# A change to a kernel

A Trainium2 kernel in Tile. Each change is traced through the code before it is run; then its result is given, and at the end why.

## The inputs

From the reference program:

~~~python
D_MODEL = 1024
BATCH = 1
SEQ = 2048
DEPTH = 1
D_MIX = D_MODEL
ATT_HEADS = 8
HEAD_DIM = 64
D_ATT = ATT_HEADS * HEAD_DIM
D_CONV = D_MIX - D_ATT
DILATED_PATTERNS = ((128, 1), (512, 4), (2048, 16))
ROPE_THETA = 500000.0
ROT_DIM = HEAD_DIM // 4
CONV_WIDTH = 31
N_MEM = 256
XATT_HEADS = 4
XATT_HEAD_DIM = D_MODEL // XATT_HEADS
D_FF = 4 * D_MODEL
D_IN = 3 * D_ATT + 2 * D_CONV
EPS = 1e-6
NEG_INF = -1e30
kernel_name = "hybrid_dilated_swa_conformer_encoder"
_drawn_inputs = setup_inputs
def setup_inputs(seed: int = 0) -> dict:
    key = jax.random.key(seed)
    ks = jax.random.split(key, 20)
    f32 = jnp.float32
    def w(k, shape, fan_in):
        return jax.random.normal(k, shape, f32) * (fan_in ** -0.5)
    def gain(k, shape):
        return 1.0 + 0.02 * jax.random.normal(k, shape, f32)
    return {
        "x": jax.random.normal(ks[0], (BATCH, SEQ, D_MODEL), f32),
        "mem": jax.random.normal(ks[1], (BATCH, N_MEM, D_MODEL), f32),
        "norm_mix_g": gain(ks[2], (DEPTH, D_MODEL)),
        "w_in": w(ks[3], (DEPTH, D_MODEL, D_IN), D_MODEL),
        "conv_w": w(ks[4], (DEPTH, CONV_WIDTH, D_CONV), CONV_WIDTH),
        "conv_b": 0.02 * jax.random.normal(ks[5], (DEPTH, D_CONV), f32),
        "conv_ln_g": gain(ks[6], (DEPTH, D_CONV)),
        "conv_ln_b": 0.02 * jax.random.normal(ks[7], (DEPTH, D_CONV), f32),
        "w_out": w(ks[8], (DEPTH, D_MIX, D_MODEL), D_MIX),
        "norm_x_g": gain(ks[9], (DEPTH, D_MODEL)),
        "norm_mem_g": gain(ks[10], (DEPTH, D_MODEL)),
        "w_xq": w(ks[11], (DEPTH, D_MODEL, D_MODEL), D_MODEL),
        "w_xk": w(ks[12], (DEPTH, D_MODEL, D_MODEL), D_MODEL),
        "w_xv": w(ks[13], (DEPTH, D_MODEL, D_MODEL), D_MODEL),
        "w_xo": w(ks[14], (DEPTH, D_MODEL, D_MODEL), D_MODEL),
        "norm_mlp_g": gain(ks[15], (DEPTH, D_MODEL)),
        "w_up": w(ks[16], (DEPTH, D_MODEL, D_FF), D_MODEL),
        "w_down": w(ks[17], (DEPTH, D_FF, D_MODEL), D_FF),
        "norm_final_g": gain(ks[18], (D_MODEL,)),
    }
def setup_inputs(seed=0):
    import zlib
    import numpy as np
    out = dict(_drawn_inputs(seed))
    spreads = {}
    factors = {'norm_mix_g': 5.658,
     'conv_b': 3.518,
     'conv_ln_g': 5.356,
     'conv_ln_b': 6.51,
     'norm_x_g': 8.0,
     'norm_mem_g': 8.0,
     'norm_mlp_g': 9.89,
     'norm_final_g': 8.463}
    for name, (base, spread) in spreads.items():
        noise = np.random.default_rng([zlib.crc32(name.encode()), seed]).standard_normal(out[name].shape)
        drawn = base * np.exp(spread * noise) if base else spread * noise
        out[name] = __import__('jax').numpy.asarray(drawn.astype(out[name].dtype))
    for name, factor in factors.items():
        out[name] = (out[name] * factor).astype(out[name].dtype)
    return out
~~~

## The kernel

This version passes the check below. Parts that the changes do not touch are left out, as marked.

~~~python
import math
from contextlib import ExitStack
from itertools import chain, islice
import numpy as np
import concourse.bass as bass
from concourse import mybir
from concourse.masks import make_identity
F32 = mybir.dt.float32
F32R = mybir.dt.float32r
F16 = mybir.dt.float16
BF16 = mybir.dt.bfloat16
I32 = mybir.dt.int32
AF = mybir.ActivationFunctionType
ALU = mybir.AluOpType
AX = mybir.AxisListType
PSUM = bass.MemoryType.PSUM
DRAM = bass.MemoryType.DRAM
P = 128
S = 2048
D = 1024
H = 8
HD = 64
DATT = 512
DCONV = 512
CW = 31
NMEM = 256
XH = 4
DFF = 4096
EPS = 1e-6
BIG = 1e30
KC = D // P
NG = S // 512
PADI = 16
ROW = 66
VW = 130
VR = 8 * VW
GV = {"mix": 0, "x": 8, "mlp": 16, "final": 24, "conv_b": 32, "ln_g": 36, "ln_b": 40}
def f(ap):
    return ap.bitcast(F32)
def hybrid_layer(ctx, tc, A, out):
    nc = tc.nc
    ACT, DVE, POOL, PE = nc.scalar, nc.vector, nc.gpsimd, nc.tensor
    def pool(name, space=None, stack=ctx, side="left"):
        kw = {"reuse_waits": "tile", "side": side} if space is None else {"space": space}
        return stack.enter_context(tc.tile_pool(name=name, bufs=1, **kw))
    def dma(o, i, q=None):
        (q or nc.sync).dma_start(o, i)
    dr = pool("dram", DRAM)
    top = pool("top", side="right")
    top.tile([P, 296], F32, name="tpad")
# ... lines 51 to 54 left out
    def ps(kind, name, shape=(P, 512), dtype=F32):
        if isinstance(banks[kind], str):
            kind = banks[kind]
        n = turn.get(kind, 0)
        turn[kind] = n + 1
        return psp.tile(list(shape), dtype, tag=f"bank{banks[kind][n % len(banks[kind])]}", name=name)
    last = {}
    def after(stack, *names):
        for nm in names:
            if nm in last:
                stack.enter_context(tc.issue_after(last[nm].ins))
    def pinned(gen, *names):
        while True:
            with ExitStack() as st:
                after(st, *names)
                if next(gen, st) is st:
                    return
            yield
    def weave(main, *sides):
        due = [0.0] * len(sides)
        for _ in main:
            for i, (side, rate) in enumerate(sides):
                due[i] += rate
                while due[i] >= 1:
                    due[i] -= 1
                    next(side, None)
    def drain(*gens):
        for g in gens:
            for _ in g:
                pass
    kscr = dr.tile([2, HD, H, 16, 160], F32R, name="kscr")
    qscr = dr.tile([2, HD, H, S], F32R, name="qscr")
    qfar = dr.tile([2, HD, H, 16, P], F32R, name="qfar")
    vtok = dr.tile([H // 2, 256 + S + 256, 2 * VW], F16, name="vtok")
    uscr = [dr.tile([P, 2080], F32, name=f"uscr{c}") for c in range(4)]
    xscr = [dr.tile([P, S], F32, name=f"xscr{k}") for k in range(KC)]
    cscr = [dr.tile([P, S], F32, name=f"cscr{c}") for c in range(4)]
    oscr = [dr.tile([S, 2 * ROW], F32, name=f"oscr{p}_1") for p in range(4)]
    ofar = [dr.tile([2, S, ROW], F32, name=f"oscr{p}_2") for p in range(4)]
    cath = [dr.tile([P, S], F32R, name=f"cath{k}") for k in range(KC)]
    catl = [dr.tile([P, S], F32R, name=f"catl{k}") for k in range(KC)]
    ascr = dr.tile([XH // 2, P, KC, 2 * NMEM], F32, name="ascr")
    bscr = dr.tile([KC, P, KC, P], F32, name="bscr")
    dscr = dr.tile([7, 4, P, 4, 256], F32, name="dscr")
    ident = cst.tile([P, P], F32, name="ident")
    make_identity(nc, ident)
    ones = cst.tile([P, 4], F32, name="ones")
    DVE.memset(ones, 1.0)
    zero = cst.tile([P, 64], F32, name="zero")
    DVE.memset(zero, 0.0)
    mhalf = cst.tile([P, 1], F32, name="mhalf")
    DVE.memset(mhalf, -0.5)
    gv = cst.tile([P, 64], F32, name="gv")
    gm = cst.tile([P, 8], F32, name="gm")
    vinv = cst.tile([P, 4], F32, name="vinv")
    vmul = cst.tile([P, 4], F32, name="vmul")
    cw = cst.tile([P, 4, 32], F32, name="cw")
    rmem = cst.tile([P, 4], F32, name="rmem")
    cst.tile([P, 56], F32, name="cpad")
    lin = ExitStack()
    def setup0():
        mvec = t2("mvec", F32, (8, P))
        dma(mvec, A["norm_mem_g"][0].rearrange("(k p) -> k p", p=P))
        pm = ps("c", "pmvec")
        PE.transpose(pm[:, 0:8], mvec, ident[0:8, 0:8])
        ACT.copy(gm, pm[:, 0:8])
    def setup():
# ... lines 122 to 124 left out
        for nm, key in (("norm_mix_g", "mix"), ("norm_x_g", "x"), ("norm_mlp_g", "mlp"),
                        ("conv_b", "conv_b"), ("conv_ln_g", "ln_g"), ("conv_ln_b", "ln_b")):
            v = A[nm][0].rearrange("(k p) -> k p", p=P)
            dma(vecs[GV[key]:GV[key] + v.shape[0], :], v)
        dma(vecs[GV["final"]:GV["final"] + 8, :], A["norm_final_g"].rearrange("(k p) -> k p", p=P))
        dma(cwn[0:CW, :], A["conv_w"][0])
        pv = ps("c", "pvec")
# ... lines 132 to 136 left out
    def gain(key, k):
        if key == "mem":
            return gm[:, k:k + 1]
        c = GV[key] + k
        return gv[:, c:c + 1]
    def rstd_col(dst, ss_ps, n, stat):
        v = stat.tile([P, 8], F32, tag="st_v", name="st_v", bufs=2)
        t = stat.tile([P, 8], F32, tag="st_t", name="st_t", bufs=2)
        DVE.tensor_scalar(v[:, :n], ss_ps, 1.0 / D, EPS, op0=ALU.mult, op1=ALU.add)
        newton_rsqrt(dst, v[:, :n], t[:, :n])
    def newton_rsqrt(dst, v, t):
        POOL.tensor_tensor(dst, v, mhalf.to_broadcast([P, v.shape[1]]), op=ALU.pow)
        DVE.tensor_tensor(t, dst, dst, op=ALU.mult)
        DVE.scalar_tensor_tensor(t, t, -0.5, v, op0=ALU.mult, op1=ALU.mult)
        DVE.scalar_tensor_tensor(dst, t, 1.5, dst, op0=ALU.add, op1=ALU.mult)
    def bcast_rows(dst_ps, col, n):
        for j in range(n):
            PE.transpose(dst_ps[:, j * P:(j + 1) * P], col[:, j:j + 1].to_broadcast([P, P]), ident)
    def wsplit2(wp, raw, name, bufs=2, shape=(P, 8, P), lo_eng=None):
        hi = wp.tile(list(shape), F32R, tag="whi", name=f"whi_{name}", bufs=bufs)
        lo = wp.tile(list(shape), F32R, tag="wlo", name=f"wlo_{name}", bufs=bufs)
        ACT.copy(hi, raw)
        (lo_eng or DVE).tensor_tensor(lo, raw, f(hi), op=ALU.subtract)
        return hi, lo
    def wcols(w, c0, n=P, rows=None):
        v = w.rearrange("(k p) m -> p k m", p=P)
        return v[:, :, c0:c0 + n] if rows is None else v[:, rows[0]:rows[1], c0:c0 + n]
    def mm3(o, lh, ll, rh, rl, first, end, more=False):
        PE.matmul(o, lh, rh, start=first, stop=False, skip_group_check=more)
        PE.matmul(o, lh, rl, start=False, stop=False, skip_group_check=more)
        last["pe"] = PE.matmul(o, ll, rh, start=False, stop=end, skip_group_check=more)
    w_in, w_out = A["w_in"][0], A["w_out"][0]
    w_xq, w_xk, w_xv, w_xo = (A[n][0] for n in ("w_xq", "w_xk", "w_xv", "w_xo"))
    w_up, w_down = A["w_up"][0], A["w_down"][0]
    def conv_load(c, n, alloc):
        u = alloc("u", (P, 542), f"cu{c}_{n}")
        dma(u, uscr[c][:, 512 * n:512 * n + 542])
        return u
    def conv_unit(c, n, alloc, u):
        acc = alloc("acc", (P, 512), f"cacc{c}_{n}")
        DVE.tensor_scalar(acc, u[:, 0:512], cw[:, c, 0:1], gain("conv_b", c), op0=ALU.mult, op1=ALU.add)
        for t in range(1, CW):
            DVE.scalar_tensor_tensor(acc, u[:, t:t + 512], cw[:, c, t:t + 1], acc, op0=ALU.mult, op1=ALU.add)
            if t % 4 == 0:
                yield
        dma(cscr[c][:, 512 * n:512 * (n + 1)], acc)
        yield
# ... lines 184 to 190 left out
        sm = alloc("sum", F32, f"lsum{n}")
        q = alloc("q", F32, f"lq{n}")
        col = [alloc(f"col{i}", F32, f"lcol{n}{i}", (P, 4)) for i in range(3)]
        def colsum(key):
            pc = ps("c", f"lps{n}{key}")
            for j in range(4):
                last["pe"] = PE.matmul(pc[:, j:j + 1], sm[:, j * P:(j + 1) * P], ones[:, 0:1], start=True, stop=True)
            return pc[:, 0:4]
        DVE.tensor_tensor(sm, cs[0], cs[1], op=ALU.add)
        DVE.tensor_tensor(sm, sm, cs[2], op=ALU.add)
        DVE.tensor_tensor(sm, sm, cs[3], op=ALU.add)
# ... lines 202 to 236 left out
    wp = pool("weights")
# ... lines 238 to 240 left out
    XH_ = {}
    XL_ = {}
    def xpool(part, i, n, name, shape=(P, 2, 512), dtype=F32R):
        return xna[n].tile(list(shape), dtype, tag=f"x{part}{i}", name=name)
    def xtiles(n):
        for i in range(KC // 2):
            for part, dst in (("h", XH_), ("l", XL_)):
                t = xpool(part, i, n, f"x{part}{i}_{n}")
                dst[2 * i, n], dst[2 * i + 1, n] = t[:, 0], t[:, 1]
    def load_nat(sp, src, name, bufs=10):
        t = [sp.tile([P, 512], F32, tag="nat", name=f"{name}_{e}", bufs=bufs) for e in range(2)]
        for e in range(2):
            dma(t[e], src[:, 512 * e:512 * e + 512])
        return t
    def nat_cols(t, k):
        return t[k // 4][:, (k % 4) * P:(k % 4 + 1) * P]
    def sumsq(sp, t, ss, j, n):
        for e in range(2):
            q = sp.tile([P, 512], BF16, tag="junk", name="junk", bufs=1)
            ACT.activation(q, t[e], AF.Square, accum_out=ss[:, n * e + j:n * e + j + 1])
    def rstd_nat(sp, nat, name):
        n = len(nat)
        ss = sp.tile([P, 8], F32, tag="ss", name=f"ss{name}", bufs=2)
        for j in range(n):
            sumsq(sp, nat[j], ss, j, n)
        r = sp.tile([P, 4], F32, tag="rs", name=f"rs{name}", bufs=2)
        DVE.tensor_tensor(ss[:, 0:n], ss[:, 0:n], ss[:, n:2 * n], op=ALU.add)
        rstd_col(r[:, 0:n], ss[:, 0:n], n, sp)
        return r
    def xprep(sp, n):
# ... lines 271 to 275 left out
        rbs = sp.tile([P, 512], F32, tag="rbs", name=f"rbs{n}", bufs=1)
        ACT.copy(rbs, rb)
        yield
        for k in range(KC):
# ... lines 280 to 282 left out
            xt = sp.tile([P, 512], F32, tag="xt", name=f"xts{n}_{k}", bufs=2)
            DVE.tensor_copy(xt, pt)
            dma(xscr[k][:, 512 * n:512 * (n + 1)], xt)
            xv = sp.tile([P, 512], F32, tag="xv", name=f"xv{n}_{k}", bufs=2)
# ... lines 287 to 290 left out
    def t2(name, dtype=F32, shape=(P, 512)):
        return lp.tile(list(shape), dtype, tag="t2", name=name, bufs=8)
    def memory(sp):
# ... lines 294 to 311 left out
        rbm = sp.tile([P, 2, NMEM], F32, tag="rbm", name="rbm")
# ... lines 313 to 316 left out
        def wtiles(name, shape=(P, 8, P)):
            i = cnt[0] % 4
            cnt[0] += 1
            if i < 2:
                return [wp.tile(list(shape), dt, tag=t, name=f"m{t}_{name}", bufs=2)
                        for t, dt in (("raw", F32), ("whi", F32R), ("wlo", F32R))]
            return [xpool(q, j, 2, f"m{q}{j}_{name}", shape, dt)
                    for q, j, dt in (("h", i - 2, F32), ("h", i, F32R), ("l", i, F32R))]
        def split(src, name, shape=(P, 8, P)):
            raw, hi, lo = wtiles(name, shape)
            dma(raw, src)
            ACT.copy(hi, raw)
            DVE.tensor_tensor(lo, raw, f(hi), op=ALU.subtract)
            return hi, lo
        def proj(w, name, th, tl):
            for j in range(KC):
                wh, wl = split(wcols(w, j * P), f"{name}{j}")
                pt = ps("mm", f"p{name}{j}")[:, 0:256]
                for k in range(KC):
                    mm3(pt, wh[:, k, :], wl[:, k, :], mh[k // 4][:, k % 4, :], ml[k // 4][:, k % 4, :],
                        k == 0, k == KC - 1)
                hv, lv = th[j // 4][:, j % 4, :], tl[j // 4][:, j % 4, :]
                ACT.copy(hv, pt)
                DVE.tensor_tensor(lv, pt, f(hv), op=ALU.subtract)
                yield
        def ttiles(name):
            return [[xpool(q, 2 + i, 3, f"t{q}{name}{i}", (P, 4, NMEM)) for i in range(2)] for q in "hl"]
# ... lines 344 to 395 left out
    def run(gens, steps):
        live = list(zip(gens, steps))
        while live:
            for g in list(live):
                for _ in range(g[1]):
                    if next(g[0], live) is live:
                        live.remove(g)
                        break
    def linear(wh, wl, n):
        pt = ps("mm", "lin")
        drain(linear_steps(pt, wh, wl, n))
        return pt
    def linear_steps(pt, wh, wl, n):
        for k in range(KC):
            mm3(pt, wh[:, k, :], wl[:, k, :], XH_[k, n], XL_[k, n], k == 0, k == KC - 1)
            if k < KC - 1:
                yield
    def pipeline(*units):
        next(units[0])
        next(units[0])
        if len(units) > 1:
            next(units[1])
        for i, u in enumerate(units):
            if i + 1 < len(units):
                next(units[i + 1])
            if i + 2 < len(units):
                next(units[i + 2])
            yield from u
    def glu(c, ns, fine=False):
        sig = {}
        def unit(x, c0):
            raw = wp.tile([P, 8, P], F32, tag="raw", name=f"raw_{x}{c}{ns[0]}", bufs=2)
# ... lines 428 to 445 left out
    def vscale():
        for pr in range(4):
# ... lines 448 to 457 left out
            with ExitStack() as st:
# ... lines 459 to 462 left out
                v = top.tile([P, 4], F32, tag="vs", name=f"vs{pr}", bufs=2)
# ... lines 464 to 470 left out
    def lin_v(g, ns):
        raws = []
        for e in range(2):
            raws.append(wp.tile([P, 8, P], F32, tag="raw", name=f"raw_v{g}{e}", bufs=2))
            dma(raws[e], wcols(w_in, 2 * DATT + 256 * g + P * e))
        yield
        wh = lbv.tile([P, 8, 256], F32R, tag="wvh", name=f"wvh{g}{ns[0]}")
        wl = lbv.tile([P, 8, 256], F32R, tag="wvl", name=f"wvl{g}{ns[0]}")
        for e, raw in enumerate(raws):
# ... lines 480 to 488 left out
        for t in range(4 * ns[0], 4 * ns[-1] + 4):
# ... lines 490 to 494 left out
            st = lbv.tile([P, 4, VW], F16, tag="vst", name=f"vst{g}_{t}", bufs=6)
# ... lines 496 to 503 left out
    def segs(c):
        o, p = [], 0
        while p < P:
            h, d = divmod(c * P + p, 48)
            m = min(48 - d, P - p)
            o.append((p, h, 16 + d, m))
            p += m
        return o
    def lin_qk(isq, c):
# ... lines 513 to 515 left out
        raw = wp.tile([P, 8, P], F32, tag="raw", name=f"raw_{nm}", bufs=2)
        if c == "r":
# ... lines 518 to 521 left out
            hi = wp.tile([P, 8, P], F32R, tag="whi", name=f"whi_{nm}", bufs=2)
            lo = wp.tile([P, 8, P], F32R, tag="wlo", name=f"wlo_{nm}", bufs=2)
# ... lines 524 to 534 left out
        def rope(n):
            t = []
            for i in range(2 if c == "r" else 0):
                t.append(t2(f"rope{i}_{nm}{n}"))
                dma(t[i], A["rope"][i, :, 512 * n:512 * (n + 1)])
            return t
        nxt = rope(0)
        yield
        def store(d, t, tail, q=None):
            if c != "r":
                for p, h, d0, m in segs(c):
                    dma(f(d[(slice(d0, d0 + m), h) + tail]), f(t[p:p + m]), q)
            else:
                v = d[(slice(0, 16), slice(0, H)) + tail]
                dma(f(v.rearrange("d h s -> (d h) s" if len(tail) == 1 else "d h r i -> (d h) r i")), f(t), q)
        w = 64 if isq else 80
        for n in range(NG):
            hf = n // 2
            i0 = 0 if isq or hf else PADI
            if n % 2 == 0:
                far = [lbk.tile([P, 16, 80], F32R, tag=f"st{x}", name=f"st{x}_{nm}{hf}", bufs=2)[:, :, 0:w] for x in "hl"]
# ... lines 556 to 575 left out
            if isq:
                o = t2(f"qh_{nm}{n}", F32R)
                l = lbk.tile([P, 512], F32R, tag="ql", name=f"ql_{nm}{n}", bufs=3)
# ... lines 579 to 593 left out
    def ln_tiles(pl):
        def alloc(role, dtype, name, shape=(P, 512)):
            if role[:3] == "col":
                return pl.tile(list(shape), F32, tag="cl_" + role, name=name)
            if role[:2] == "cs":
                return pl.tile(list(shape), F32, tag="u" if role[2] < "2" else "acc", name=name, bufs=2)
            return pl.tile(list(shape), dtype, tag="vr", name=name, bufs=2)
        return alloc
    def conv_units(pl, n, cs=(0, 1, 2, 3), ahead=True):
        def alloc(role, shape, name):
            return pl.tile(list(shape), F32, tag=role, name=name, bufs=2)
        u = conv_load(cs[0], n, alloc)
        yield
        yield
        for i, c in enumerate(cs):
            nxt = conv_load(cs[i + 1], n, alloc) if ahead and i + 1 < len(cs) else None
            yield from conv_unit(c, n, alloc, u)
            u = nxt or (conv_load(cs[i + 1], n, alloc) if i + 1 < len(cs) else None)
    def conv(pl, n):
        yield from pinned(conv_units(pl, n), "dve")
        yield from conv_ln(n, ln_tiles(pl))
    def both(*gens):
        for _ in zip(*gens):
            yield
        drain(*gens)
    def edges():
        zrow = wp.tile([64, 1, VR], F16, tag="raw", name="zrow", bufs=2)
        DVE.memset(zrow, 0.0)
        zb = zrow.to_broadcast([64, 4, VR])
        for t0 in (0, 256 + S):
            dma(vtok[:, t0:t0 + 256].rearrange("r (q x) e -> q r (x e)", q=64), zb)
        for c in range(4):
            dma(uscr[c][:, 0:15], zero[:, 0:15])
            dma(uscr[c][:, 15 + S:2080], zero[:, 0:17])
# ... lines 628 to 658 left out
        for _ in range(4):
            next(steps)
        weave(islice(steps, 8), (conv0, 1))
        for _ in range(4):
# ... lines 663 to 666 left out
    kq = pool("att_keys", side="right")
    aq = pool("att_q", side="right")
    mask = pool("mask", side="right").tile([P, 6 * 256 + P], F32, name="mask")
    dma(mask, A["masks"])
    wk = pool("att_work", side="right")
    wk.tile([P, 144], F32, name="wpad")
    def att_probs(pat, m, so, dst, mn):
        nk = dst.shape[1]
        last["dve"] = DVE.tensor_tensor_reduce(dst, so, mask[:, 256 * m:256 * m + nk], 1.0, 3e38, ALU.add, ALU.min, mn)
        last["act"] = ACT.activation(dst, dst, AF.Exp, bias=mn, scale=-1.0)
    def att_turn(sm):
        pt = ps("T", "pt", (P, 4, P))
        for j in range(4):
            last["pe"] = PE.transpose(pt[:, j, :], sm[:, j, :], ident)
        ph = wk.tile([P, 4, P], F16, tag="ph", name="ph", bufs=3)
        pl = wk.tile([P, 4, P], F16, tag="pl", name="pl", bufs=3)
        ACT.copy(ph, pt)
        DVE.tensor_tensor(pl, pt, ph, op=ALU.subtract)
        return ph, pl
    def att_pv(o, th_, tl_, vv, first, end):
        PE.matmul(o, th_, vv[:, 0:HD + 1], start=first, stop=False)
        PE.matmul(o[:, 0:HD], th_, vv[:, HD + 2:VW], start=False, stop=False)
        last["pe"] = PE.matmul(o, tl_, vv[:, 0:HD + 1], start=False, stop=end)
    def low_parts(pl, n, bufs, tag):
        t = [pl.tile([P, n], F32R, tag=f"{tag}{i}", name=f"{tag}{i}") for i in range(bufs)]
        for x in t:
            POOL.memset(f(x[64:P]), 0.0)
        return t
    def keys_of(h, p):
        k = kq.tile([P, 16, 64], F32R, tag="k", name=f"k{p}{h}", bufs=2)
        dma(f(k), f(kscr[:, :, h].rearrange("x d r i -> (x d) r i")[:, :, 32 * p:32 * p + 64]))
        return k
    def load_keys(h, p, slot=0):
        k = None
        if p:
            k = keys_of(h, p)
        qh = kq.tile([P, 512], F32R, tag="qh", name=f"qh{p}{h}", bufs=2)
        ql = qlow[slot]
        cols = slice(512 * p, 512 * p + 512)
        for x in range(2):
            dma(f(qh[64 * x:64 * x + 64]), f(qscr[0, :, h, cols]))
        dma(f(ql[0:64]), f(qscr[1, :, h, cols]))
        return k, (qh, ql)
    def turned(h, p, q):
        qh = kq.tile([P, 512], F32R, tag="qh", name=f"qt{p}{h}", bufs=2)
        for d, t in ((qh, q[0]), (qlow[1][0:64], q[1][0:64])):
            POOL.tensor_copy(d.rearrange("p (b i) -> p b i", b=4), t.rearrange("p (i b) -> p b i", b=4))
        return qh, qlow[1]
    def far_keys(p2_, h):
        k = p2_.tile([P, 16, 144], F32R, tag="k3", name=f"k3_{h}", bufs=2)
        dma(f(k), f(kscr[:, :, h].rearrange("x d r i -> (x d) r i")[:, :, 0:144]))
        return k
    def far_q(h, e):
        t = kq.tile([P, 1024], F32R, tag="k", name=f"qh3_{h}{e}", bufs=2)
        ql = qlow3[e]
        for x, d in ((0, t[0:64]), (0, t[64:P]), (1, ql[0:64])):
            dma(f(d), f(qfar[x, :, h, 8 * e:8 * e + 8, :].rearrange("d r i -> d (r i)")))
        return t, ql
    def att_far(p2_, h, k, vt, q, done):
        pr, hh = divmod(h, 2)
        o8 = {}
        def unit(rq, qh, ql):
            if rq % 2 == 0:
                o8[0] = p2_.tile([P, 8, ROW], F32, tag="o3", name=f"o3_{h}{rq}", bufs=2)
            o2 = o8[0]
            os_ = o2[:, 4 * (rq % 2):4 * (rq % 2) + 4]
            sm = wk.tile([P, 4, P], F32, tag="sm", name="sm", bufs=3)
# ... lines 734 to 766 left out
    def load_sum(p, pr):
        ld = aq.tile([P, 2, 4, 2, ROW], F32, tag="ld", name=f"ld{p}{pr}")
        ts = slice(512 * p, 512 * (p + 1))
        dma(ld[:, 0].rearrange("p j h e -> p j (h e)"), oscr[pr][ts].rearrange("(j p) e -> p j e", p=P))
        for hh in range(2):
            dma(ld[:, 1, :, hh], ofar[pr][hh, ts].rearrange("(j p) e -> p j e", p=P))
        return ld
    lds = {}
    def combine(p, pr, o0):
# ... lines 776 to 784 left out
        sm_ = top.tile([P, 5, 8], F32, tag="csm", name=f"csm{p}{pr}")
        e3 = top.tile([P, 3, 4, 2], F32, tag="ce", name=f"ce{p}{pr}")
        mm_ = sm_[:, 0].rearrange("p (j h) -> p j h", h=2)
        W = DVE if end else POOL
# ... lines 789 to 810 left out
        W.tensor_tensor(e3, e3, d2.unsqueeze(1).to_broadcast([P, 3, 4, 2]), op=ALU.mult)
        at = aq.tile([P, 4, 2, HD], F32, tag="cat", name=f"cat{p}{pr}")
# ... lines 813 to 820 left out
        ct = [cats[0][x, pr] if end else aq.tile([P, 512], F32R, tag=f"ct{x}", name=f"ct{x}{p}{pr}") for x in "hl"]
# ... lines 822 to 832 left out
    def att_units(p, far, then):
# ... lines 834 to 839 left out
        def load_v(pr, pats):
            q = POOL if p == 1 and pr == 0 else None
            if 2 in pats and far:
                vt[2] = far.tile([P, 16, 2 * VW], F16, tag="v3", name=f"v3_{pr}")
                dma(vt[2].rearrange("i r e -> i (r e)"), vtok[pr][256:256 + S].rearrange("(i r) e -> i (r e)", r=16))
            if 0 in pats:
                vt[0] = aq.tile([P, 5, 2 * VW], F16, tag="v1", name=f"v1_{p}{pr}")
# ... lines 847 to 849 left out
            if 1 in pats:
                vt[1] = aq.tile([P, 2, 4, 2 * VW], F16, tag="v2", name=f"v2_{p}{pr}")
# ... lines 852 to 854 left out
        def unit(pr, hh, pat, g, k, q_, opt, o0):
            if pat and not g and not hh:
                o1[0] = (far if far and pr % 2 == 0 else aq).tile([P, 4, 2, ROW], F32, tag="o1", name=f"o1_{p}{pr}")
            os_ = o1[0] if pat else o0
            sp_ = ps("S", "s")
            sm = wk.tile([P, 4, P], F32, tag="sm", name="sm", bufs=3)
# ... lines 861 to 907 left out
        for pr in range(H // 2):
            K = [load_keys(2 * pr + hh, p, hh) for hh in range(2)] if far else None
            o0 = aq.tile([P, 4, 2, ROW], F32, tag="o0", name=f"o0_{p}{pr}", bufs=2)
            tail = []
            for hh in range(2):
# ... lines 913 to 922 left out
                for pat in order:
                    if far and pr == H // 2 - 1 and pat == order[1]:
                        tail.append((hh, k, qs))
                        continue
                    opt = []
                    yield from [unit(pr, hh, pat, g, k, qs[pat], opt, o0) for g in range(2)]
                    if not far and pat == 0 and h < H - 1:
                        nxt = load_keys(h + 1, p)
            for hh, k, qs in tail:
                opt = []
                yield from [unit(pr, hh, order[1], g, k, qs[order[1]], opt, o0) for g in range(2)]
    def att(p, far=None):
        comb = iter(())
        def then(pr, o0):
            nonlocal comb
            drain(comb)
            comb = combine(p, pr, o0)
            next(comb)
# ... lines 941 to 952 left out
        for _ in comb:
            yield
    turn_w = [0]
    def wpost(src, name, shape=(P, 8, P)):
        raw = wp.tile(list(shape), F32, tag="raw", name=f"raw_{name}", bufs=2)
        dma(raw, src)
        n = turn_w[0]
        turn_w[0] += 1
        return wsplit2(wq if n % 4 > 1 else wp, raw, name, shape=shape)
    def wdown(p, fg, m):
        raw = wp.tile([P, 4, 256], F32, tag="raw", name=f"raw_d{p}{fg}_{m}", bufs=2)
        dma(raw, wcols(w_down, m * 256, 256, (4 * fg, 4 * fg + 4)))
        n = turn_w[0]
        turn_w[0] += 1
        w = wsplit2(wq if n % 4 > 1 else wp, raw, f"d{p}{fg}_{m}", shape=(P, 4, 256))
        if fg < 7 and fg % 3 == p:
            (b11, b12), (b21, b22) = ([raw[:, 2 * a:2 * a + 2, P * b:P * b + P] for b in range(2)] for a in range(2))
            for o, x, y in ((b11, b12, b11), (b12, b22, b12), (b22, b22, b11), (b21, b21, b22)):
                DVE.tensor_tensor(o, x, y, op=ALU.subtract)
            dma(dscr[fg, m], raw)
        return w
    wout = {}
    def ahead(m):
        raw = wp.tile([P, 8, P], F32, tag="raw", name=f"raw_o0{m}", bufs=2)
        dma(raw, wcols(w_out, m * P))
        yield
        wout[m] = wsplit2(wp, raw, f"o0{m}")
        turn_w[0] += 1
        yield
    banks.update(mm=(0, 1), S=(3, 4), T=(5, 6), O=(7, 2), c="T")
    qlow = low_parts(kq, 512, 2, "ql")
    with ExitStack() as st:
        p2_ = pool("att_far", stack=st, side="right")
        p2_.tile([P, 16, 144], F32R, tag="k3", name="k3", bufs=2)
        qlow3 = low_parts(p2_, 1024, 2, "ql3")
        p2_.tile([P, 176], F32, name="farpad")
        rest = pinned(pipeline(*(u for c in range(4) for u in glu(c, (2, 3), True)), ahead(0), ahead(1)), "pe")
        for _ in range(38):
            next(rest)
        c01 = []
        def ln_alloc(role, dtype, name, shape=(P, 512)):
            if role[:3] == "col":
                return top.tile(list(shape), F32, tag="cl_" + role, name=name)
            if role in ("cs0", "cs1"):
                if not c01:
                    c01.append(aq.tile([P, 2, 512], F32, tag="ld", name="lc01"))
                return c01[0][:, int(role[2])]
            if role in ("cs2", "cs3", "sum"):
                return aq.tile(list(shape), F32, tag={"cs2": "cth", "cs3": "ctl", "sum": "cat"}[role], name=name)
            return t2(name, dtype)
# ... lines 1003 to 1009 left out
    banks.update(mm=(0, 1, 2), O=(7,))
    wq = pool("w_post", side="right")
    xp_ = pool("post_x")
    zp = pool("post_z")
# ... lines 1014 to 1016 left out
    def tmp(name, bufs=4, dtype=F32, shape=(P, 512)):
        return pp.tile(list(shape), dtype, tag="tmp", name=name, bufs=bufs)
    def xquad(q, j, name):
        return xp_.tile([P, 4, 512], F32R, tag=f"x{q}{j}", name=name)
    def ytile(q, k, name, dtype=F32R):
        return yp.tile([P, 512], dtype, tag=f"y{q}{k}", name=name)
    def add_sq(hsl, ssum, first):
        if first:
            ACT.activation(ssum, hsl, AF.Square)
        else:
            q = tmp("sq")[:, 0:hsl.shape[1]]
            ACT.activation(q, hsl, AF.Square)
            DVE.tensor_tensor(ssum, ssum, q, op=ALU.add)
    def ssum_tile(name):
        return pp.tile([P, 512], F32, tag="ssum", name=f"ssum{name}", bufs=2)
    def rstd_from(ssum):
        pc = ps("c", "nps")
        n = ssum.shape[1] // P
        for j in range(n):
            PE.matmul(pc[:, j:j + 1], ssum[:, j * P:(j + 1) * P], ones[:, 0:1], start=True, stop=True)
        r = top.tile([P, 8], F32, tag="nr", name="nr", bufs=2)
        rstd_col(r[:, 0:n], pc[:, 0:n], n, top)
        return r
    def load_cat(p, half):
        d = cats.setdefault(p, {})
        for q in "hl":
            t = xquad(q, half, f"cat{q}{p}{half}")
            for e in range(4):
                d[q, 4 * (1 - half) + e] = t[:, e]
        for j in range(2):
            load_pair(p, half, j)
    def load_pair(p, half, j):
        for q, src in (("h", cath), ("l", catl)):
            for e in range(1 if p == 0 and half and j else 2):
                k = 4 * (1 - half) + 2 * j + e
                dma(f(cats[p][q, k]), f(src[k][:, 512 * p:512 * (p + 1)]))
    def resid_linear(load, rhs, korder, resid, hs, ssum, key, y, name, steps=False, wide=False):
        for ms in ((0, 1, 2, 3) if wide else (0, 1, 2), () if wide else (3,), (4,), (5,), (6,), (7,)):
            wt = [load(m) for m in ms]
# ... lines 1056 to 1073 left out
    def post(p):
# ... lines 1075 to 1078 left out
        hs = [zp.tile([P, 512], F32, tag=f"z{m}", name=f"h{p}_{m}") for m in range(KC)]
        def ytiles(name):
            return {(q, k): ytile(q, k, f"{name}{q}{p}_{k}") for k in range(KC) for q in "hl"}
        def from_x(m):
            x = tmp("res")
            dma(x, xscr[m][:, ts])
            return x
# ... lines 1086 to 1093 left out
        def soft(sp_, t):
            mx = top.tile([P, 2], F32, tag="xmx", name="xmx", bufs=3)
            dn = top.tile([P, 2], F32, tag="xdn", name="xdn", bufs=3)
# ... lines 1097 to 1107 left out
        def turn_probs(pth, ptl, t, pe):
            pb = ps("T", "ptx", (P, 4, P))
            for z in range(4):
                PE.transpose(pb[:, z, :], pe[:, P * z:P * z + P], ident)
            sl = slice(P * t, P * t + P)
            ACT.copy(pth[:, :, sl], pb)
            DVE.tensor_tensor(ptl[:, :, sl], pb, f(pth[:, :, sl]), op=ALU.subtract)
# ... lines 1115 to 1139 left out
        for _ in range(3):
# ... lines 1141 to 1149 left out
        FG = 8
# ... lines 1151 to 1153 left out
        for fg in range(FG):
            hh = {}
            for q in "hl":
                t = xquad(q, fg % 2, f"hh{q}{p}_{fg}")
                for j in range(4):
                    hh[q, j] = t[:, j]
            for c in range(4):
                wh, wl = wpost(wcols(w_up, fg * 512 + c * P), f"u{p}{fg}_{c}")
                pt = ps("mm", "up")
                for k in range(KC):
                    mm3(pt, wh[:, k, :], wl[:, k, :], y["h", k], y["l", k], k == 0, k == KC - 1)
                r = tmp("rl")
                last["dve"] = DVE.scalar_tensor_tensor(r, pt, 0.0, rsb, op0=ALU.max, op1=ALU.mult)
                ACT.activation(r, r, AF.Square)
                ACT.copy(hh["h", c], r)
                DVE.tensor_tensor(hh["l", c], r, f(hh["h", c]), op=ALU.subtract)
                yield
            if fg == FG - 1:
                fsum = ssum_tile(f"f{p}")
                load_cat(p + 1, 0)
            def down(mp2, wh, wl):
                for e in range(2):
                    m = 2 * mp2 + e
                    es = slice(P * e, P * e + P)
                    pt = ps("mm", "dn")
                    for k in range(4):
                        mm3(pt, wh[:, k, es], wl[:, k, es], hh["h", k], hh["l", k], k == 0, k == 3)
                    last["dve"] = DVE.tensor_tensor(hs[m], hs[m], pt, op=ALU.add)
                    if fg == FG - 1:
                        add_sq(hs[m], fsum, m == 0)
            for mp2 in range(4):
                down(mp2, *wdown(p, fg, mp2))
# ... lines 1186 to 1192 left out
        for j in range(4):
            c0 = P * j
            for g in range(2):
                ot = ytile("l", 2 * j + g, f"ot{p}{c0}{g}", F32)
                pt = ps("T", "ot")
                for i in range(4):
                    PE.transpose(pt[:, P * i:P * i + P], fin[4 * g + i][:, c0:c0 + P], ident)
                if g:
                    ACT.activation(ot, pt, AF.Copy, scale=r[:, j:j + 1])
                else:
                    DVE.tensor_scalar(ot, pt, r[:, j:j + 1], None, op0=ALU.mult)
                dma(out[0, 512 * p + c0:512 * p + c0 + P, 512 * g:512 * (g + 1)], ot)
            yield
    def last_mlp(hs, y, rsb):
        FG, p = 8, NG - 1
        banks.update(up=(4, 5, 6, 7), ux=(0, 1), uy=(2, 3), tr=(0, 1, 2, 3))
        acc = [xp_.tile([P, 4, 512], F32, tag=f"x{q}0", name=f"rows{q}") for q in "hl"]
        grow = aq.tile([P, D], F32, tag="ld", name="gain_row")
        dma(grow, A["norm_final_g"].unsqueeze(0).to_broadcast([P, D]))
        def row(t):
            return acc[t // 2][:, 2 * (t % 2):2 * (t % 2) + 2].rearrange("p a m -> p (a m)")
        def to_rows(g):
            t, c = divmod(g, 2)
            pt = ps("tr", f"hT{g}")
            for i in range(4):
                PE.transpose(pt[:, P * i:P * i + P], hs[4 * c + i][:, P * t:P * t + P], ident)
            ACT.copy(row(t)[:, 512 * c:512 * c + 512], pt)
        def split(t, src):
            ACT.copy(t[0], src)
            DVE.tensor_tensor(t[1], src, f(t[0]), op=ALU.subtract)
        def hidden(fg, c):
            wh, wl = wpost(wcols(w_up, fg * 512 + c * P), f"u{p}{fg}_{c}")
            pt = ps("up", "up")
            for k in range(KC):
                mm3(pt, wh[:, k, :], wl[:, k, :], y["h", k], y["l", k], k == 0, k == KC - 1)
                if fg == 0 and c < 2 and k % 2:
                    to_rows(4 * c + k // 2)
            r = tmp("rl") if c else cv.tile([P, 512], F32, tag="vr", name="rl", bufs=2)
            last["dve"] = DVE.scalar_tensor_tensor(r, pt, 0.0, rsb, op0=ALU.max, op1=ALU.mult)
            ACT.activation(r, r, AF.Square)
            return r
        def halves(x):
            return x.rearrange("p (j t) -> p j t", j=2)
        q1 = [xquad(q, 1, f"hq{q}") for q in "hl"]
        z1 = [[zp.tile([P, 512], F32R, tag=f"z{3 * i + n}", name=f"hz{i}{n}") for n in range(3)] for i in range(2)]
        A1, S3 = ([halves(x[:, n]) for x in q1] for n in range(2))
        A2 = [x[:, 2:4] for x in q1]
        S12, S4 = [x[0:2] for x in z1], [halves(x[2]) for x in z1]
        def parts(rs_, c):
            r, j = rs_[c], c % 2
            lo, hi = r[:, 0:256], r[:, 256:512]
            if c < 2:
                split([x[:, j] for x in A1], lo)
                DVE.tensor_tensor(lo, lo, hi, op=ALU.subtract)
                split([x[:, j] for x in S3], lo)
            else:
                r0 = rs_[j]
                split([x[:, j] for x in A2], r)
                DVE.tensor_tensor(r0[:, 256:512], r0[:, 256:512], hi, op=ALU.add)
                DVE.tensor_tensor(r0[:, 0:256], hi, r0[:, 0:256], op=ALU.subtract)
                split([x[j] for x in S12], r0)
                DVE.tensor_tensor(lo, lo, r0[:, 0:256], op=ALU.subtract)
                split([x[:, j] for x in S4], lo)
        def seven(fg):
            def direct(a, b):
                v = w_down.rearrange("(k p) (m h c) -> p k m h c", p=P, m=4, h=2)
                return [v[:, 4 * fg + 2 * a + j, :, b, :] for j in range(2)]
            def sums(a, b):
                v = dscr[fg].rearrange("m p k (h c) -> p k m h c", h=2)
                return [v[:, 2 * a + j, :, b, :] for j in range(2)]
            left, right = slice(0, 256), slice(256, 512)
            half = {"A11": A1, "S3": S3, "S4": S4, "A12": [x[:, :, left] for x in A2], "A22": [x[:, :, right] for x in A2]}
            at = {k: (lambda x, j, t, k=k: half[k][x][:, j, P * t:P * t + P]) for k in half}
            at["S2"] = lambda x, j, t: S12[x][j][:, P * t:P * t + P]
            at["S1"] = lambda x, j, t: S12[x][j][:, 256 + P * t:256 + P * t + P]
            X, Y, Z = ([ps(kind, "dn") for _ in range(2)] for kind in ("ux", "uy", "uy"))
            for n, (key, w, pts, more, t0, c0) in enumerate((
                    ("A11", direct(0, 0), X, False, 0, 0), ("A12", direct(1, 0), Y, False, 0, 0),
                    ("S2", sums(1, 1), X, True, 0, 1), ("S1", sums(0, 0), Z, False, 2, 1),
                    ("S3", sums(0, 1), X, True, 2, 1), ("S4", direct(1, 1), Z, True, 0, 1),
                    ("A22", sums(1, 0), X, True, 2, 0))):
                raw = wp.tile([P, 2, 512], F32, tag="raw", name=f"raw_d{p}{fg}{n}", bufs=2)
                for j in range(2):
                    dma(raw[:, j].rearrange("p (m c) -> p m c", m=4), w[j])
                i = turn_w[0]
                turn_w[0] += 1
                wh, wl = wsplit2(wq if i % 4 > 1 else wp, raw, f"d{p}{fg}_{n}", shape=(P, 2, 512))
                for t in range(2):
                    for j in range(2):
                        mm3(pts[t], at[key](0, j, t), at[key](1, j, t), wh[:, j], wl[:, j], not more and j == 0, j == 1,
                            more)
                    a = row(t0 + t).rearrange("p (m h c) -> p m h c", m=4, h=2)[:, :, c0, :]
                    last["dve"] = DVE.tensor_tensor(a, a, pts[t].rearrange("p (m c) -> p m c", m=4), op=ALU.add)
        rs_ = []
        for fg in range(FG - 1):
            for c in range(4):
                if c or not fg:
                    rs_.append(hidden(fg, c))
                parts(rs_, c)
            rs_ = [hidden(fg + 1, 0)]
            seven(fg)
        fg = FG - 1
        hh = [xquad(q, 1, f"hh{q}") for q in "hl"]
        for c in range(4):
            r = hidden(fg, c) if c else rs_[0]
            split([x[:, c] for x in hh], r)
        ws = [[wpost(wcols(w_down, 512 * c, 512, (4 * fg + 2 * z, 4 * fg + 2 * z + 2)), f"d{p}{fg}_{c}{z}", (P, 2, 512))
               for z in range(2)] for c in range(2)]
        ss = top.tile([P, 8], F32, tag="fin", name="fin")
        for t in range(4):
            for c in range(2):
                pt = ps("tr", "dn")
                for k in range(4):
                    wh, wl = ws[c][k // 2]
                    mm3(pt, *(x[:, k, P * t:P * t + P] for x in hh), wh[:, k % 2], wl[:, k % 2], k == 0, k == 3)
                a = row(t)[:, 512 * c:512 * c + 512]
                DVE.tensor_tensor(a, a, pt, op=ALU.add)
                ACT.activation(tmp("sq"), a, AF.Square, accum_out=ss[:, 2 * t + c:2 * t + c + 1])
            sq = top.tile([P, 1], F32, tag="fsq", name="fsq", bufs=2)
            DVE.tensor_tensor(sq, ss[:, 2 * t:2 * t + 1], ss[:, 2 * t + 1:2 * t + 2], op=ALU.add)
            r = top.tile([P, 8], F32, tag="nr", name="nr", bufs=2)
            rstd_col(r[:, 0:1], sq, 1, top)
            for c in range(2):
                a = row(t)[:, 512 * c:512 * c + 512]
                DVE.scalar_tensor_tensor(a, a, r[:, 0:1], grow[:, 512 * c:512 * c + 512], op0=ALU.mult, op1=ALU.mult)
                dma(out[0, 512 * p + P * t:512 * p + P * (t + 1), 512 * c:512 * c + 512], a, nc.scalar if c else None)
# ... lines 1319 to 1337 left out
    def m01(valid):
        return np.where(valid, np.float32(0), big).astype(np.float32)
# ... lines 1340 to 1356 left out
_INS = ['x', 'mem', 'norm_mix_g', 'w_in', 'conv_w', 'conv_b', 'conv_ln_g', 'conv_ln_b', 'w_out', 'norm_x_g',
        'norm_mem_g', 'w_xq', 'w_xk', 'w_xv', 'w_xo', 'norm_mlp_g', 'w_up', 'w_down', 'norm_final_g']
_OUTS = [((1, 2048, 1024), 'float32')]
def kernel(**inputs):
# ... lines 1361 to 1369 left out
    for name, a in src.items():
        a = _np.ascontiguousarray(a)
        arrays[f"in_{name}_dram"] = a
        args[name] = nc.dram_tensor(f"in_{name}_dram", a.shape, _mybir.dt.from_np(a.dtype), kind="ExternalInput").ap()
    outs = []
    for i, (shape, dtype) in enumerate(_OUTS):
        dt = _mybir.dt.from_np(_np.dtype(dtype))
        outs.append(nc.dram_tensor(f"out_{i}_dram", shape, dt, kind="ExternalOutput").ap())
# ... lines 1378 to 1383 left out
~~~

## The check

Each version is built for the chip and then run in the instruction-level simulator with its race detector on. The run must end, and the outputs must be finite and agree with the reference within bounds. A version can fail by a data race, a semaphore race, a deadlock, NaN or inf, wrong values, a read of memory that it has not written, or a refusal by the build. The simulator fills memory that was never written with NaN and refuses most reads of bytes that still belong to an earlier tile. Tile gives a tile its slot at its first write; tiles of one tag take their slots in the order in which the code first writes them, while other ready work may be reordered; a deadlock over slots is found when the kernel is built. The race detector takes semaphore waits and drains, with what follows from them, as order. Queue order serves between TensorE's matmuls and transposes, except in the row-tile case below; on another engine it does not order a compute instruction's write after an earlier compute instruction's read, whatever the distance. It also counts as data races, when nothing orders them, two engines on one PSUM bank and 32-partition quadrant, reads included; two matmuls from different row tiles of one tiling mode into one bank and quadrant; and two Pool instructions in which different Q7 cores both read or both write the same 16 partitions, the cores being counted from each operand's start partition. A wait on an engine's compute instruction covers its earlier compute instructions. Most reads of SBUF or PSUM bytes last written under another tensor's name are refused, padding included.

## Change 1, to the kernel above

~~~diff
--- before.py
+++ after.py
@@ -95,7 +95,6 @@
     catl = [dr.tile([P, S], F32R, name=f"catl{k}") for k in range(KC)]
     ascr = dr.tile([XH // 2, P, KC, 2 * NMEM], F32, name="ascr")
     bscr = dr.tile([KC, P, KC, P], F32, name="bscr")
-    dscr = dr.tile([7, 4, P, 4, 256], F32, name="dscr")
     ident = cst.tile([P, P], F32, name="ident")
     make_identity(nc, ident)
     ones = cst.tile([P, 4], F32, name="ones")
@@ -959,18 +958,6 @@
         n = turn_w[0]
         turn_w[0] += 1
         return wsplit2(wq if n % 4 > 1 else wp, raw, name, shape=shape)
-    def wdown(p, fg, m):
-        raw = wp.tile([P, 4, 256], F32, tag="raw", name=f"raw_d{p}{fg}_{m}", bufs=2)
-        dma(raw, wcols(w_down, m * 256, 256, (4 * fg, 4 * fg + 4)))
-        n = turn_w[0]
-        turn_w[0] += 1
-        w = wsplit2(wq if n % 4 > 1 else wp, raw, f"d{p}{fg}_{m}", shape=(P, 4, 256))
-        if fg < 7 and fg % 3 == p:
-            (b11, b12), (b21, b22) = ([raw[:, 2 * a:2 * a + 2, P * b:P * b + P] for b in range(2)] for a in range(2))
-            for o, x, y in ((b11, b12, b11), (b12, b22, b12), (b22, b22, b11), (b21, b21, b22)):
-                DVE.tensor_tensor(o, x, y, op=ALU.subtract)
-            dma(dscr[fg, m], raw)
-        return w
     wout = {}
     def ahead(m):
         raw = wp.tile([P, 8, P], F32, tag="raw", name=f"raw_o0{m}", bufs=2)
@@ -1182,7 +1169,7 @@
                     if fg == FG - 1:
                         add_sq(hs[m], fsum, m == 0)
             for mp2 in range(4):
-                down(mp2, *wdown(p, fg, mp2))
+                down(mp2, *wpost(wcols(w_down, mp2 * 256, 256, (4 * fg, 4 * fg + 4)), f"d{p}{fg}_{mp2}", (P, 4, 256)))
                 yield
         load_cat(p + 1, 1)
         r = rstd_from(fsum)
@@ -1207,8 +1194,9 @@
         FG, p = 8, NG - 1
         banks.update(up=(4, 5, 6, 7), ux=(0, 1), uy=(2, 3), tr=(0, 1, 2, 3))
         acc = [xp_.tile([P, 4, 512], F32, tag=f"x{q}0", name=f"rows{q}") for q in "hl"]
-        grow = aq.tile([P, D], F32, tag="ld", name="gain_row")
-        dma(grow, A["norm_final_g"].unsqueeze(0).to_broadcast([P, D]))
+        grow = [wk.tile([P, 512], F32, tag="sm", name=f"gain_row{c}", bufs=3) for c in range(2)]
+        for c in range(2):
+            dma(grow[c], A["norm_final_g"][512 * c:512 * c + 512].unsqueeze(0).to_broadcast([P, 512]))
         def row(t):
             return acc[t // 2][:, 2 * (t % 2):2 * (t % 2) + 2].rearrange("p a m -> p (a m)")
         def to_rows(g):
@@ -1253,44 +1241,57 @@
                 split([x[j] for x in S12], r0)
                 DVE.tensor_tensor(lo, lo, r0[:, 0:256], op=ALU.subtract)
                 split([x[:, j] for x in S4], lo)
-        def seven(fg):
-            def direct(a, b):
-                v = w_down.rearrange("(k p) (m h c) -> p k m h c", p=P, m=4, h=2)
-                return [v[:, 4 * fg + 2 * a + j, :, b, :] for j in range(2)]
-            def sums(a, b):
-                v = dscr[fg].rearrange("m p k (h c) -> p k m h c", h=2)
-                return [v[:, 2 * a + j, :, b, :] for j in range(2)]
+        def room(n, name):
+            if n < 2:
+                t = kq.tile([P, 1024], F32R, tag="k", name=name, bufs=2)
+            elif n == 2:
+                t = aq.tile([P, 1024], F32R, tag="ld", name=name)
+            elif n == 3:
+                t = aq.tile([P, 1024], F32R, tag="v2", name=name)
+            else:
+                return mask[:, 0:1024].rearrange("p (j m) -> p j m", j=2)
+            return f(t).rearrange("p (j m) -> p j m", j=2)
+        def quarter(fg, z, h):
+            t = room(2 * z + h, f"b{fg}{z}{h}")
+            dma(t, wcols(w_down, 512 * h, 512, (4 * fg + 2 * z, 4 * fg + 2 * z + 2)))
+            return t
+        def seven(fg, b):
             left, right = slice(0, 256), slice(256, 512)
             half = {"A11": A1, "S3": S3, "S4": S4, "A12": [x[:, :, left] for x in A2], "A22": [x[:, :, right] for x in A2]}
             at = {k: (lambda x, j, t, k=k: half[k][x][:, j, P * t:P * t + P]) for k in half}
             at["S2"] = lambda x, j, t: S12[x][j][:, P * t:P * t + P]
             at["S1"] = lambda x, j, t: S12[x][j][:, 256 + P * t:256 + P * t + P]
             X, Y, Z = ([ps(kind, "dn") for _ in range(2)] for kind in ("ux", "uy", "uy"))
+            sums = {"S2": (b[4], b[1, 1], b[0, 0]), "S1": (b[0, 0], b[0, 1], b[0, 0]), "S3": (b[0, 1], b[1, 1], b[0, 1]),
+                    "A22": (b[1, 0], b[1, 0], b[4])}
             for n, (key, w, pts, more, t0, c0) in enumerate((
-                    ("A11", direct(0, 0), X, False, 0, 0), ("A12", direct(1, 0), Y, False, 0, 0),
-                    ("S2", sums(1, 1), X, True, 0, 1), ("S1", sums(0, 0), Z, False, 2, 1),
-                    ("S3", sums(0, 1), X, True, 2, 1), ("S4", direct(1, 1), Z, True, 0, 1),
-                    ("A22", sums(1, 0), X, True, 2, 0))):
-                raw = wp.tile([P, 2, 512], F32, tag="raw", name=f"raw_d{p}{fg}{n}", bufs=2)
-                for j in range(2):
-                    dma(raw[:, j].rearrange("p (m c) -> p m c", m=4), w[j])
+                    ("A11", b[0, 0], X, False, 0, 0), ("A12", b[1, 0], Y, False, 0, 0),
+                    ("S2", b[4], X, True, 0, 1), ("S1", b[0, 0], Z, False, 2, 1),
+                    ("S3", b[0, 1], X, True, 2, 1), ("S4", b[1, 1], Z, True, 0, 1),
+                    ("A22", b[1, 0], X, True, 2, 0))):
                 i = turn_w[0]
                 turn_w[0] += 1
-                wh, wl = wsplit2(wq if i % 4 > 1 else wp, raw, f"d{p}{fg}_{n}", shape=(P, 2, 512))
+                wh, wl = wsplit2(wq if i % 4 > 1 else wp, w, f"d{p}{fg}_{n}", shape=(P, 2, 512))
+                for k in {0: ("S1", "S2"), 1: ("S3", "A22")}.get(n, ()):
+                    o, x, y_ = sums[k]
+                    DVE.tensor_tensor(o, x, y_, op=ALU.subtract)
                 for t in range(2):
                     for j in range(2):
                         mm3(pts[t], at[key](0, j, t), at[key](1, j, t), wh[:, j], wl[:, j], not more and j == 0, j == 1,
                             more)
-                    a = row(t0 + t).rearrange("p (m h c) -> p m h c", m=4, h=2)[:, :, c0, :]
-                    last["dve"] = DVE.tensor_tensor(a, a, pts[t].rearrange("p (m c) -> p m c", m=4), op=ALU.add)
+                    a = row(t0 + t)[:, 512 * c0:512 * c0 + 512]
+                    last["dve"] = DVE.tensor_tensor(a, a, pts[t], op=ALU.add)
         rs_ = []
         for fg in range(FG - 1):
+            b = {4: room(4, "b")}
             for c in range(4):
                 if c or not fg:
                     rs_.append(hidden(fg, c))
+                for h in range(2) if 0 < c < 3 else ():
+                    b[c - 1, h] = quarter(fg, c - 1, h)
                 parts(rs_, c)
             rs_ = [hidden(fg + 1, 0)]
-            seven(fg)
+            seven(fg, b)
         fg = FG - 1
         hh = [xquad(q, 1, f"hh{q}") for q in "hl"]
         for c in range(4):
@@ -1314,7 +1315,7 @@
             rstd_col(r[:, 0:1], sq, 1, top)
             for c in range(2):
                 a = row(t)[:, 512 * c:512 * c + 512]
-                DVE.scalar_tensor_tensor(a, a, r[:, 0:1], grow[:, 512 * c:512 * c + 512], op0=ALU.mult, op1=ALU.mult)
+                DVE.scalar_tensor_tensor(a, a, r[:, 0:1], grow[c], op0=ALU.mult, op1=ALU.mult)
                 dma(out[0, 512 * p + P * t:512 * p + P * (t + 1), 512 * c:512 * c + 512], a, nc.scalar if c else None)
     for p in range(NG):
         main = post(p)
~~~

### Trace

1. Hunks in order.
 - The `dscr` DRAM tile [7, 4, P, 4, 256] goes.
 - `wdown` goes: raw load, split, four DVE subtracts, store to `dscr`.
 - `post` calls `wpost(..., (P, 4, 256))` instead.
 - `grow` becomes two [P, 512] tiles in `wk` tag "sm" (bufs 3), no longer one in `aq` tag "ld".
 - `room` and `quarter` are new: `kq` "k", `aq` "ld", `aq` "v2", and columns 0:1024 of `mask`.
 - `seven` takes `b`, makes the B-side sums in SBUF, and uses column halves of 512 instead of interleaved 128s.
 - The fg loop loads four quarters per fg.
 - The final scaling reads `grow[c]`.

2. Removal of `dscr` and `wdown`. The printed readers of `dscr` were `sums` in `seven`, now replaced. The only printed caller of `wdown` was the `post` loop. `wpost` allocates raw with `list(shape)`, loads `wcols(w_down, mp2 * 256, 256, (4 * fg, 4 * fg + 4))`, bumps `turn_w` once and chooses the pool by the same `n % 4`. It returns (hi, lo) of [P, 4, 256], and `down` indexes `wh[:, k, es]` with k in 0..3 and es up to 256. For fg=7, mp2=3 the columns are 768:1024 and the row blocks 28:32, inside 32. The subtracts changed raw only after the split, so the products in `post` do not change.

3. Sizes of the borrowed slots.
 - "k": [P, 16, 64] and [P, 1024] F32R are both 4096 bytes, with bufs=2 in both.
 - "ld": 2·4·2·66 = 1056 fp32 = 4224 bytes, and the new tile takes 4096.
 - "v2": 2·4·260 F16 = 4160 bytes, and the new tile takes 4096.
 - "sm": 4·128 fp32 = 2048 bytes, and [P, 512] is 2048.
 - `mask`: width 6·256+128 = 1664, and 1024 is used.
 No tag grows. Both `aq` tags have the default of one buffer, as in their earlier uses.

4. Contents of the quarters. `b[z, h]` holds row blocks 4fg+2z, 4fg+2z+1 and columns 512h..512h+511. `wcols` gives [P, 2, 512], equal to the view from `rearrange("p (j m) -> p j m", j=2)`. At c=1 the loop fills b[0,0] and b[0,1] through rooms 0 and 1; at c=2 it fills b[1,0] and b[1,1] through rooms 2 and 3. All four exist before `seven(fg, b)`. At fg=6 the blocks are 24..27. The conditional iterable `range(2) if 0 < c < 3 else ()` parses as intended and is empty for c=0 and c=3.

5. Are the B sums right after in-place updates? The old `dscr` held T1 = B12−B11, T3 = B22−B12, T2 = B22−T1 and B21−T2. By hand now:
 - n=0: `wsplit2` reads b[0,0] = B11. The tuple ("S1", "S2") then runs S1 first: b00 = B12−B11 = T1. S2 follows: b4 = B22−b00 = T2.
 - n=1: `wsplit2` reads b[1,0] = B21. S3: b01 = B22−B12 = T3. A22: b10 = B21−b4 = B21−T2.
 - n=2 splits b4 = T2, n=3 splits b00 = T1, n=4 splits b01 = T3, n=5 splits b11 = B22 (never overwritten), n=6 splits b10 = B21−T2.
 The suspicion was that S2 would want the original b00. It wants T1, and the tuple order supplies it. All seven operands equal the old ones apart from the new column grouping.

6. Do the outputs land in the matching columns? The h-half of B is now columns 512h..512h+511, and the accumulator is `row(t0 + t)[:, 512 * c0:512 * c0 + 512]`, [P, 512] against a [P, 512] PSUM tile. X = A11·B11 goes to c0=0 and Y = A12·B21 to c0=0. X + S2·T2 goes to rows 0,1 at c0=1. Z = S1·T1 goes to rows 2,3 at c0=1, X + S3·T3 likewise. Z + S4·B22 goes to rows 0,1 at c0=1, and X + A22·(B21−T2) to rows 2,3 at c0=0. This gives C12 = U1+Z and C22 = U2+S1·T1, the same identities as before. `to_rows` writes feature columns 512c from `hs[4c+i]`, so columns are in natural order, and the last fg adds `512 * c` slices to the same layout. Nothing is permuted.

7. PSUM. Banks ux (0,1) and uy (2,3) and the `more` flags are untouched. X gets start at its first matmul in n=0 only; later groups add without start. That is the rule the Trainium skill's page on PSUM gives for accumulation: the first matmul clears the written bits, later ones add. The DVE reads between groups follow the same pattern on the same tiles, one PSUM input per instruction.

8. Write-after-read on the in-place sums. DVE and ACT both read b00 in `wsplit2`, then DVE writes it at n=0. Queue order does not serve on DVE, so a wait is needed. The tiles are ordinary pool tiles and the accesses go through their views, so Tile records the read and the write on one tile and makes the semaphore. The in-place step `DVE.tensor_tensor(lo, lo, hi)` after `split(..., lo)` in `parts` needs the same tracking. The view is a bitcast plus rearrange of the same bytes, so it overlaps the recorded read. For b4, ACT and DVE read it at n=2 of fg, and the next write is at n=0 of fg+1 on the same `mask` tile; this is tracked likewise.

9. Is `mask` still wanted by attention? Its printed readers are in `att_probs`. `last_mlp` is for p = NG−1 and att(3) has been consumed before it, since `load_cat(p + 1, ...)` in post(2) needs its results. Even a late attention read emitted earlier would be a tracked predecessor of the DVE write. The b4 bytes are written under the name `mask` and read under it after S2 covers all 1024 columns. No stale mask value is read.

10. Slot deadlock? In code order: seven(fg) with its last reads of b00 at n=3, b01 and b11 at n=4 and n=5, b10 at n=6; then `hidden(fg+1, 1)`, then quarter(fg+1, 0, h). Tag "k" takes b00, b01, b00', b01' with two slots, so b00' waits on reads from the earlier `seven`. "ld" and "v2" have one slot each and wait on seven(fg) too. No instruction of seven(fg) comes after those loads in code, so nothing waits in a ring, even with the loads at the head of the SP queue. At fg=0 the predecessors are attention's key, sum and V tiles, whose readers come earlier. The two `grow` tiles hold two of three "sm" slots to the end, and no later "sm" tile is printed in `last_mlp`. Freeing "ld" from `grow` is what lets b10 use it; with the old one-buffer `grow` alive this would have locked.

11. Other legality. The new subtracts are fp32, SBUF only, all starting at partition 0, so the two-input quadrant hazard that the Trainium skill's VectorE page describes does not arise. Loads have source and destination both fp32 through `f(t)`, so an SP-issued DMA casts nothing. Matmul operands remain F32R tiles from `wsplit2`, [P, 2, 512] = 4096 bytes, as before. `grow[c]` is a [P, 512] broadcast of the right gain slice, fully written by its DMA.

12. Names. `y_` leaves the closure's `y` for `hidden`; `k` in the sums loop is not used later by the matmuls, and the `at` lambdas bind k by default argument. Left-out lines of `post`, `att_units` and `combine` are not guessed at.

13. Weighing. No fault was met on the traced paths. The riskiest new access is the in-place rewrite of b[0,0] and b[1,0] right after the split reads them, together with b4 in `mask`. The order "S1", "S2" then "S3", "A22" closes the values, and dependencies on one tile close the ordering. The forecast is that the version builds, ends and agrees with the reference; residual doubt lies in unseen lines that share the "k", "ld", "v2" or "sm" tags.

Verdict before the run: it passes the check (chance of passing: 90 in 100).

### Result

The version passed the check. It also gave the right result on a Trainium2 chip.

## Why change 1 passed

A near version deadlocked:

~~~text
DeadlockException: Deadlock detected!
Tile b111_24853 (needed by I-24854, InstDMACopy from kernel.py::47) is waiting for a slot of tag 'v2' of pool 'att_q' (bufs=1); all of that tag's slots are held by b011_24541.
Tile b010_24538 (needed by I-24539, InstDMACopy from kernel.py::47) is waiting for a slot of tag 'ld' of pool 'att_q' (bufs=1); all of that tag's slots are held by gain_row_24362.
Tile raw_u31_3_24865 (needed by I-24866, InstDMACopy from kernel.py::47) is waiting for a slot of tag 'raw' of pool 'weights' (bufs=2); all of that tag's slots are held by raw_u31_1_24771, raw_u31_2_24816.
[cut]
~~~

From that version to this one:

~~~diff
--- before.py
+++ after.py
@@ -1195,6 +1195,7 @@
         banks.update(up=(4, 5, 6, 7), ux=(0, 1), uy=(2, 3), tr=(0, 1, 2, 3))
         acc = [xp_.tile([P, 4, 512], F32, tag=f"x{q}0", name=f"rows{q}") for q in "hl"]
-        grow = aq.tile([P, D], F32, tag="ld", name="gain_row")
-        dma(grow, A["norm_final_g"].unsqueeze(0).to_broadcast([P, D]))
+        grow = [wk.tile([P, 512], F32, tag="sm", name=f"gain_row{c}", bufs=3) for c in range(2)]
+        for c in range(2):
+            dma(grow[c], A["norm_final_g"][512 * c:512 * c + 512].unsqueeze(0).to_broadcast([P, 512]))
         def row(t):
             return acc[t // 2][:, 2 * (t % 2):2 * (t % 2) + 2].rearrange("p a m -> p (a m)")
@@ -1253,7 +1254,5 @@
         def quarter(fg, z, h):
             t = room(2 * z + h, f"b{fg}{z}{h}")
-            v = w_down.rearrange("(k p) (m h c) -> p k m h c", p=P, m=4, h=2)
-            for j in range(2):
-                dma(t[:, j].rearrange("p (m c) -> p m c", m=4), v[:, 4 * fg + 2 * z + j, :, h, :])
+            dma(t, wcols(w_down, 512 * h, 512, (4 * fg + 2 * z, 4 * fg + 2 * z + 2)))
             return t
         def seven(fg, b):
@@ -1281,6 +1280,6 @@
                         mm3(pts[t], at[key](0, j, t), at[key](1, j, t), wh[:, j], wl[:, j], not more and j == 0, j == 1,
                             more)
-                    a = row(t0 + t).rearrange("p (m h c) -> p m h c", m=4, h=2)[:, :, c0, :]
-                    last["dve"] = DVE.tensor_tensor(a, a, pts[t].rearrange("p (m c) -> p m c", m=4), op=ALU.add)
+                    a = row(t0 + t)[:, 512 * c0:512 * c0 + 512]
+                    last["dve"] = DVE.tensor_tensor(a, a, pts[t], op=ALU.add)
         rs_ = []
         for fg in range(FG - 1):
@@ -1317,5 +1316,5 @@
             for c in range(2):
                 a = row(t)[:, 512 * c:512 * c + 512]
-                DVE.scalar_tensor_tensor(a, a, r[:, 0:1], grow[:, 512 * c:512 * c + 512], op0=ALU.mult, op1=ALU.mult)
+                DVE.scalar_tensor_tensor(a, a, r[:, 0:1], grow[c], op0=ALU.mult, op1=ALU.mult)
                 dma(out[0, 512 * p + P * t:512 * p + P * (t + 1), 512 * c:512 * c + 512], a, nc.scalar if c else None)
     for p in range(NG):
~~~

The weak point is the single slot of tag "ld" in pool `att_q`. `room` places the quarter z=1, h=0 there: `t = aq.tile([P, 1024], F32R, tag="ld", name=name)`. The gain row is loaded before the fg loop and last read in the closing `DVE.scalar_tensor_tensor(...)`, after every `seven`.

The near version kept `grow` in "ld". Its message says so: `b010` waits for "ld", whose slots are held by `gain_row`. `seven(0)` needs `b010` for "A12". The gain row's last reader uses rows that `seven` must first add to, so neither can go on. `b111` waiting on `b011` for "v2", and `raw_u31_3` on two "raw" tiles, are likely consequences of that stalled `seven(0)`. The deciding rule is that a slot is freed only after its tile's last use, which for the gain row is its last reader; the message shows the slot still held.

Here `grow` is two 2048-byte tiles in `wk` tag "sm", `bufs=3`, and no later "sm" tile is printed in `last_mlp`. Each remaining holder of "k", "ld" or "v2" is a quarter whose last split is in `seven(fg)`, before the next `quarter` loads, or likely an attention tile read earlier.

The sums also hold: "S1" runs before "S2", so b[4] becomes B22−(B12−B11), and "A22" then subtracts it from B21.

The trace in hindsight. The forecast was right. Step 10 decided it: it followed the slots and said that "with the old one-buffer `grow` alive this would have locked", which the near version's message confirms. Steps 5 and 6 closed the values. Recounted: "ld" 4224 bytes against 4096, "v2" 4160 against 4096, "sm" 2048 against 2048, mask 1664 columns with 1024 used.

Step 9's claim that att(3) is finished before `last_mlp`, and step 10's claim about attention's tiles at fg=0, rest on left-out lines. The pass settles that no deadlock or wrong value arises there in this build. It also brought no report against the in-place rewrites that step 8 left to Tile's tracking. The chip run gave the right result as well.

To carry over. When a change lends a one-buffer tag to tiles inside a loop, list every tile already holding that tag and find its last use; a holder read only after the loop deadlocks if that read depends on results that need those tiles.
